# A change to a kernel

A Trainium2 kernel in Tile. Each change is traced through the code before it is run; then its result is given, and at the end why.

## The inputs

From the reference program:

~~~python
D_MODEL = 2048
BATCH = 1
SEQ = 256
DEPTH = 1
EPS = 1e-6
ROPE_THETA = 10000.0
Q_BLOCK = 128
MLA_HEADS = 8
MLA_Q_RANK = 768
MLA_KV_RANK = 512
MLA_NOPE = 128
MLA_ROPE = 64
MLA_V = 128
MLA_QK = MLA_NOPE + MLA_ROPE
DIFF_HEADS = 8
DIFF_HD = 64
DIFF_VD = 2 * DIFF_HD
PEER_HEADS = 8
PEER_NKEYS = 128
PEER_EXPERTS = PEER_NKEYS * PEER_NKEYS
PEER_QDIM = 256
PEER_HALF = PEER_QDIM // 2
PEER_TOPK = 16
PEER_CHUNK = 128
OFF_CQ = 0
OFF_CKV = OFF_CQ + MLA_Q_RANK
OFF_KR = OFF_CKV + MLA_KV_RANK
OFF_DQ = OFF_KR + MLA_ROPE
OFF_DK = OFF_DQ + DIFF_HEADS * 2 * DIFF_HD
OFF_DV = OFF_DK + DIFF_HEADS * 2 * DIFF_HD
OFF_GATE = OFF_DV + DIFF_HEADS * DIFF_VD
IN_COLS = OFF_GATE + 2 * D_MODEL
DEPTH_2 = 2
RET_HEADS = 4
RET_HEAD_DIM = D_MODEL // 2 // RET_HEADS
RET_WIDTH = RET_HEADS * RET_HEAD_DIM
CONV_WIDTH = D_MODEL - RET_WIDTH
CONV_K = 3
RET_CHUNK = 128
EVEN_IN = 4 * RET_WIDTH + 4 * CONV_WIDTH
ATTN_HEAD_DIM = 64
ATTN_Q_HEADS = D_MODEL // ATTN_HEAD_DIM
WINDOW = 128
def setup_inputs(seed=0):
    out = dict(first_inputs(seed))
    for name, value in second_inputs(seed + 1).items():
        if name != "x":
            out[name + "_2"] = value
    return out
def setup_inputs(seed=0):
    import zlib
    import numpy as np
    out = dict(_drawn_inputs(seed))
    spreads = {}
    factors = {'b_gate': 4.206,
     'g_cq': 5.305,
     'g_ckv': 3.95,
     'od_norm_w_2': 8.0,
     'od_q_norm_w_2': 8.0,
     'od_k_norm_w_2': 8.0,
     'od_sinks_2': 56.242}
    for name, (base, spread) in spreads.items():
        noise = np.random.default_rng([zlib.crc32(name.encode()), seed]).standard_normal(out[name].shape)
        drawn = base * np.exp(spread * noise) if base else spread * noise
        out[name] = __import__('jax').numpy.asarray(drawn.astype(out[name].dtype))
    for name, factor in factors.items():
        out[name] = (out[name] * factor).astype(out[name].dtype)
    return out
~~~

## The kernel

This version passes the check below. Parts that the changes do not touch are left out, as marked.

~~~python
import math
from collections import deque
from contextlib import ExitStack
import numpy as np
import concourse.bacc as bacc
import concourse.bass as bass
import concourse.tile as tile
from concourse import mybir
from concourse.bass_utils import run_bass_kernel_spmd
from concourse.masks import make_identity
F32 = mybir.dt.float32
F32R = mybir.dt.float32r
F16 = mybir.dt.float16
U32 = mybir.dt.uint32
AF = mybir.ActivationFunctionType
ALU = mybir.AluOpType
AX = mybir.AxisListType
PSUM = bass.MemoryType.PSUM
P = 128
T = 256
D = 2048
EPS = 1e-6
NEG = -1e30
LAMBDA_INIT = 0.8 - 0.6 * math.exp(-0.3 * 0)
GAINS = [("g_norm1", 16), ("g_cq", 6), ("g_ckv", 4), ("g_norm2", 16), ("g_final", 16),
         ("ev_norm", 16), ("od_norm", 16), ("g_subln", 1)]
GOFF = {}
_o = 0
for _n, _k in GAINS:
    GOFF[_n] = _o
    _o += _k
NGAIN = _o
LOOK = 3
VPE = 1024
class Builder:
    def __init__(self, tc, d, ctx):
        self.tc, self.nc, self.d, self.ctx = tc, tc.nc, d, ctx
        pool = lambda name, bufs, **kw: ctx.enter_context(tc.tile_pool(name=name, bufs=bufs, **kw))
        self.cst = pool("cst", 1)
        self.sl = pool("sl", 1)
        self.rawp = pool("rawp", 4)
        self.hip = pool("hip", 4)
        self.lop = pool("lop", 4)
        self.evp = pool("evp", 6)
        self.smp = pool("smp", 4)
        self.accp = pool("accp", 4, space=PSUM)
        self.trp = pool("trp", 2, space=PSUM)
        self.sdp = pool("sdp", 2, space=PSUM)
        self.queue = deque()
        self.hook = None
        self.tasks = []
        self.credit = 0.0
        self.now = 0
        self.seq = 0
        self.plan = []
        self.ready = {}
        self.nprep = 0
        self.ncons = 0
    def slot(self, tag, shape, dt=F32, name=None):
        return self.sl.tile(shape, dt, tag=tag, name=name or tag)
    def pair(self, tag, dt, name):
        t = self.slot(tag, [P, 32, T], dt, name=name)
        return t[:, 0:16], t[:, 16:32]
    def ev(self, shape=(P, 512), dt=F32):
        return self.evp.tile(list(shape), dt, tag="ev", name="ev")
    def at(self, shape=(P, 512), dt=F32):
        return self.atp.tile(list(shape), dt, tag="at", name="at")
    def acc(self):
        return self.accp.tile([P, 512], F32, tag="acc", name="acc")
    def tr(self):
        return self.trp.tile([P, 512], F32, tag="tr", name="tr")
    def sd(self):
        return self.sdp.tile([P, 512], F32, tag="sd", name="sd")
    def small(self, n, tag, dt=F32, bufs=None):
        return self.smp.tile([P, n], dt, tag=tag, name=tag, **({"bufs": bufs} if bufs else {}))
    def add_plan(self, w):
        nb, kc, _, kk, n = w.shape
        step = 2 if n <= 512 else 1
        for b in range(nb):
            for c in range(kc):
                for k0 in range(0, kk, step):
                    self.plan.append((w[b, c][:, k0:min(kk, k0 + step)], min(step, kk - k0), n))
    def prep(self, upto):
        nc = self.nc
        while self.nprep < min(upto, len(self.plan)):
            src, ks, n = self.plan[self.nprep]
            raw = self.rawp.tile([P, ks, n], F32, tag="raw", name="raw")
            nc.sync.dma_start(raw, src)
            hi = self.hip.tile([P, ks, n], F32R, tag="hi", name="hi")
            lo = self.lop.tile([P, ks, n], F32R, tag="lo", name="lo")
            nc.scalar.activation(hi, raw, AF.Copy)
            nc.vector.tensor_tensor(lo, raw, hi.bitcast(F32), op=ALU.subtract)
            self.ready[self.nprep] = [(hi[:, k], lo[:, k]) for k in range(ks)]
            self.nprep += 1
    def next_part(self):
        self.prep(self.ncons + 1 + LOOK)
        parts = self.ready.pop(self.ncons)
        self.ncons += 1
        return parts
    def spawn(self, gen, label=""):
        if gen is None:
            return
        self.seq += 1
        self.advance([gen, 0, self.seq, label, True], new=True)
    def later(self, fn, label=""):
        self.seq += 1
        self.queue.append((fn, self.seq, label))
    def advance(self, task, new=False):
        try:
            wait = next(task[0])
            task[1] = self.now + (wait or 1)
            if new:
                self.tasks.append(task)
        except StopIteration:
            if not new:
                self.tasks.remove(task)
    def tick(self, rate=0.0):
        self.now += 1
        for task in list(self.tasks):
            if task[1] <= self.now:
                self.advance(task)
        self.credit = min(self.credit + rate, 2.0)
        while self.credit >= 1.0 and self.queue:
            fn, seq, label = self.queue[0]
            if any(t[2] < seq and t[4] for t in self.tasks):
                break
            self.credit -= 1.0
            self.queue.popleft()
            self.advance([fn(), 0, seq, label, False], new=True)
    def settle(self):
        while any(t[4] for t in self.tasks):
            self.tick()
    def flush(self, label=None):
        busy = lambda: (any(label is None or t[3] == label for t in self.tasks)
                        or any(label is None or l == label for _, _, l in self.queue))
        while busy():
            self.tick(1.0)
    def dense(self, w, lhs, evac, rate=0.5):
        nc = self.nc
        nb, kc, _, kk, n = w.shape
        for b in range(nb):
            accs = [self.acc() for _ in range(2)]
            k = 0
            while k < kc * kk:
                if b == 0 and k >= (kc - 1) * kk:
                    self.settle()
                for wh, wl in self.next_part():
                    for t in range(2):
                        xh, xl = lhs(k, t)
                        o = accs[t][:, :n]
                        nc.tensor.matmul(o, xh, wh, start=(k == 0), stop=False)
                        nc.tensor.matmul(o, xh, wl, start=False, stop=False)
                        nc.tensor.matmul(o, xl, wh, start=False, stop=(k == kc * kk - 1))
                    k += 1
                self.tick(rate)
                if self.hook:
                    self.hook()
            for t in range(2):
                self.spawn(evac(b, t, accs[t][:, :n]))
# ... lines 160 to 173 left out
    def transpose4(self, row, n=4):
        ps = self.tr()
        for j in range(n):
            self.nc.tensor.transpose(ps[:, j * P:(j + 1) * P], row[:, j * P:(j + 1) * P], self.ident)
        return ps.rearrange("p (k t) -> p k t", t=P)[:, :n]
    def split_evac(self, ps, hi, lo, gain=None, scale=1.0, row_gain=None):
        nc = self.nc
        n = ps.shape[1]
# ... lines 182 to 192 left out
    def row_to_lhs(self, row, HI, LO, kt, t, n=4, gain=None, scale=1.0):
        ps = self.transpose4(row, n)
        s = slice(t * P, (t + 1) * P)
        self.split_evac(ps, HI[:, kt:kt + n, s], LO[:, kt:kt + n, s],
                        None if gain is None else gain[:, kt:kt + n], scale)
    def rope(self, u, H, half, cos, sin, out):
        nc = self.nc
        w = H * 2 * half
        v = lambda a: a.rearrange("p (h s d) -> p h s d", s=2, d=half)
        m1, m2 = self.at([P, w]), self.at([P, w])
        cb = cos.unsqueeze(1).to_broadcast([P, 2 * H, half])
        sb = sin.unsqueeze(1).to_broadcast([P, 2 * H, half])
        f = lambda a: a.rearrange("p (h d) -> p h d", d=half)
        nc.vector.tensor_tensor(f(m1), f(u), cb, op=ALU.mult)
        nc.vector.tensor_tensor(f(m2), f(u), sb, op=ALU.mult)
        self.rope_combine(m1, m2, half, out)
    def rope_combine(self, m1, m2, half, out):
        nc = self.nc
        v = lambda a: a.rearrange("p (h s d) -> p h s d", s=2, d=half)
        a, b = v(m1), v(m2)
        nc.vector.tensor_tensor(out[:, :, 0], a[:, :, 0], b[:, :, 1], op=ALU.subtract)
        nc.vector.tensor_tensor(out[:, :, 1], a[:, :, 1], b[:, :, 0], op=ALU.add)
    def softmax_bank(self, ps, nh, W, mask, scale, sink=None):
# ... lines 216 to 235 left out
        if sink is not None:
            es = self.small(nh, "sm_es")
            nc.vector.tensor_tensor(es, sink, nm, op=ALU.add)
            nc.scalar.activation(es, es, AF.Exp)
            nc.vector.tensor_tensor(sm, sm, es, op=ALU.add)
        rr = self.small(nh, "sm_r")
        nc.vector.reciprocal(rr, sm)
        return s, rr
    def p_transposed(self, p, n=4):
        flat = p.rearrange("p h w -> p (h w)")
        ps = self.tr()
        for j in range(n):
            self.nc.tensor.transpose(ps[:, j * P:(j + 1) * P], flat[:, j * P:(j + 1) * P], self.ident)
        pT = self.at([P, n, P])
        self.nc.scalar.activation(pT, ps.rearrange("p (k t) -> p k t", t=P)[:, :n], AF.Copy)
        return pT
    def load(self, tile_, src):
        self.nc.gpsimd.dma_start(tile_, src)
    def cload(self, name, shape, dt=F32, pool=None):
        t = (pool or self.cst).tile(shape, dt, tag=name, name=name)
        self.load(t, self.d[name])
        return t
    def bload(self, name, n, pool=None):
        t = (pool or self.cst).tile([P, n], F32, tag=name, name=name)
        self.load(t, self.d[name].to_broadcast([P, n]))
        return t
    def build(self):
        nc, d = self.nc, self.d
        for w in ("w_ckvq", "w_kr", "w_ukv", "w_uq", "w_dqkv", "w_gate", "w_oa", "w_out1", "w_qp"):
            if w == "w_oa":
                wa, wb = d["w_oa"], d["w_ob"]
                for b in range(4):
                    for ww in (wa, wb):
                        self.add_plan(ww[b:b + 1])
            else:
                self.add_plan(d[w])
        for w in ("ev_in", "ev_out", "od_in", "od_out"):
            self.add_plan(d[w])
        cst = self.cst
        self.mhalf = cst.tile([P, 8], F32, tag="mhalf", name="mhalf")
        nc.gpsimd.memset(self.mhalf, -0.5)
        self.ident = cst.tile([P, P], F32, tag="ident", name="ident")
        make_identity(nc, self.ident)
        wz = cst.tile([P, 512], F16, tag="wz", name="wz")
        nc.vector.memset(wz, 0.0)
        wp = self.sd()
        for _ in range(14):
            nc.tensor.matmul(wp, wz[:, :P], wz, start=True, stop=True)
        self.block1()
        self.peer()
        self.even()
        self.odd()
    def stat_sum(self, ss4, tag):
        out = self.cst.tile([P, 2], F32, tag=tag + "_ss", name=tag + "_ss")
        self.nc.vector.tensor_reduce(out, ss4, axis=AX.X, op=ALU.add)
        return out
    def block1(self):
        nc, d, cst = self.nc, self.d, self.cst
        ph = ExitStack()
        ppool = ph.enter_context(self.tc.tile_pool(name="ph1", bufs=1))
        self.atp = ph.enter_context(self.tc.tile_pool(name="at1", bufs=8))
        gains = cst.tile([P, NGAIN], F32, tag="gains", name="gains")
        nc.sync.dma_start(gains, d["gains"])
        G = lambda n: gains[:, GOFF[n]:GOFF[n] + dict(GAINS)[n]]
        self.G = G
        h1 = self.pair("A", F32R, "h1")
        h1h, h1l = h1
        xt_all = self.slot("B", [P, 16, T], name="xt")
# ... lines 304 to 313 left out
        ss1 = cst.tile([P, 2], F32, tag="ss1", name="ss1")
        xr = self.slot("D", [P, 2, D])
        nc.sync.dma_start(xr, d["x"])
        junk = self.slot("G", [P, 2, D], name="junk")
        for t in range(2):
            nc.scalar.activation(junk[:, t], xr[:, t], AF.Square, accum_out=ss1[:, t:t + 1])
        r1 = cst.tile([P, 2], F32, tag="r1", name="r1")
# ... lines 321 to 327 left out
        lq = ppool.tile([P, 4, 64], F32, tag="lq", name="lq")
        self.load(lq.rearrange("p a b -> p (a b)"), d["lambda_qk"].to_broadcast([P, 256]))
        lp = ppool.tile([P, 2, 64], F32, tag="lp", name="lp")
        lqv = lq.rearrange("p (a b) c -> p a b c", b=2)
        nc.vector.tensor_tensor(lp, lqv[:, :, 0], lqv[:, :, 1], op=ALU.mult)
        ls = ppool.tile([P, 2], F32, tag="ls", name="ls")
        nc.vector.tensor_reduce(ls, lp, axis=AX.X, op=ALU.add)
        nc.scalar.activation(ls, ls, AF.Exp)
        nlam = ppool.tile([P, 1], F32, tag="nlam", name="nlam")
# ... lines 337 to 341 left out
        cgain = cst.tile([P, 10], F32, tag="cgain", name="cgain")
        nc.vector.tensor_copy(cgain[:, 0:4], G("g_ckv"))
        nc.vector.tensor_copy(cgain[:, 4:10], G("g_cq"))
        ssl = cst.tile([P, 2, 3], F32, tag="ssl", name="ssl")
        rkv = cst.tile([P, 2], F32, tag="rkv", name="rkv")
        rq = cst.tile([P, 2], F32, tag="rq", name="rq")
# ... lines 348 to 351 left out
        def ev_lat(b, t, ps):
            row = self.ev()
            nc.scalar.activation(row, ps, AF.Copy, scale=r1[:, t:t + 1])
            j = self.ev()
            nc.scalar.activation(j, row, AF.Square, accum_out=ssl[:, t, b:b + 1])
            yield 2
            self.row_to_lhs(row, clh, cll, 4 * b, t, 4, cgain)
# ... lines 359 to 375 left out
        sq = cst.tile([P, 2], F32, tag="sq", name="sq")
        nc.vector.tensor_tensor(sq, ssl[:, :, 1], ssl[:, :, 2], op=ALU.add)
        self.rsqrt(rq, sq, 2, 768)
        def to_T(row, dst, n, t):
            tp = self.transpose4(row, n)
            nc.vector.tensor_copy(dst[:, :, t * P:(t + 1) * P], tp)
        def ev_ukv(b, t, ps):
            if b < 2:
                row = self.ev()
                nc.scalar.activation(row, ps, AF.Copy, scale=rkv[:, t:t + 1])
                yield 2
                to_T(row, knT[:, 4 * b:4 * b + 4], 4, t)
            else:
                nc.scalar.activation(vM[:, t, (b - 2) * 512:(b - 1) * 512], ps, AF.Copy, scale=rkv[:, t:t + 1])
        def ev_uq(b, t, ps):
            row = self.ev()
            nc.scalar.activation(row, ps, AF.Copy, scale=rq[:, t:t + 1])
            if b < 2:
                yield 2
                to_T(row, qnT[:, 4 * b:4 * b + 4], 4, t)
            else:
                rr = self.ev()
                self.rope(row, 8, 32, cos64[:, t], sin64[:, t],
                          rr.rearrange("p (h s d) -> p h s d", h=8, s=2))
                yield 2
                to_T(rr, qrT, 4, t)
# ... lines 402 to 405 left out
        def mla_unit(t, h0, nh):
            W = P * (t + 1)
# ... lines 408 to 435 left out
        dv = ppool.tile([P, 2, 1024], F32, tag="dv", name="dv")
        def ev_dqkv(b, t, ps):
            if b < 4:
                row = self.ev()
                nc.scalar.activation(row, ps, AF.Copy, scale=r1[:, t:t + 1])
                rr = self.ev()
                self.rope(row, 8, 32, cos64[:, t], sin64[:, t],
                          rr.rearrange("p (h s d) -> p h s d", h=8, s=2))
                yield 2
                to_T(rr, dqk[:, 4 * b:4 * b + 4], 4, t)
            else:
                nc.scalar.activation(dv[:, t, (b - 4) * 512:(b - 3) * 512], ps, AF.Copy, scale=r1[:, t:t + 1])
# ... lines 448 to 452 left out
        def diff_unit(t, h0, nh, first, last):
            W = P * (t + 1)
# ... lines 455 to 503 left out
        def ev_gate(b, t, ps):
            if t == 0:
                bg = ppool.tile([P, 512], F32, tag="bg", name="bg")
                self.load(bg, d["b_gate"][:, b * 512:(b + 1) * 512].to_broadcast([P, 512]))
                bgs[0] = bg
            dst = (ga if b < 4 else gb)[:, t, (b % 4) * 512:(b % 4 + 1) * 512]
            nc.vector.scalar_tensor_tensor(dst, ps, r1[:, t:t + 1], bgs[0], op0=ALU.mult, op1=ALU.add)
            nc.scalar.activation(dst, dst, AF.Tanh, scale=0.5)
# ... lines 512 to 514 left out
        oT = lambda o: (lambda k, t: (oTh[:, o + k, t * P:(t + 1) * P], oTl[:, o + k, t * P:(t + 1) * P]))
        xres = self.slot("D", [P, 2, D], name="xres")
        self.xres = xres
        self.load(xres, d["x"])
        for b in range(4):
            sl = slice(b * 512, (b + 1) * 512)
            def ev_a(_, t, ps, sl=sl):
                nc.vector.scalar_tensor_tensor(ga[:, t, sl], ga[:, t, sl], 1.0, ps, op0=ALU.add, op1=ALU.mult)
            def ev_b(_, t, ps, sl=sl, b=b):
                nc.vector.scalar_tensor_tensor(gb[:, t, sl], gb[:, t, sl], 1.0, ps, op0=ALU.add, op1=ALU.mult)
                nc.vector.tensor_tensor(ga[:, t, sl], ga[:, t, sl], gb[:, t, sl], op=ALU.add)
                yield 2
                self.row_to_lhs(ga[:, t, sl], mTh, mTl, 4 * b, t, 4, scale=0.5)
            self.dense(d["w_oa"][b:b + 1], oT(0), ev_a)
            self.dense(d["w_ob"][b:b + 1], oT(8), ev_b)
        h2h, h2l = self.pair("B", F32R, "h2")
        ss2 = cst.tile([P, 2, 4], F32, tag="ss2", name="ss2")
        def ev_out(b, t, ps):
            sl = slice(b * 512, (b + 1) * 512)
            nc.vector.tensor_tensor(xres[:, t, sl], ps, xres[:, t, sl], op=ALU.add)
            j = self.ev()
            nc.scalar.activation(j, xres[:, t, sl], AF.Square, accum_out=ss2[:, t, b:b + 1])
            yield 2
            self.row_to_lhs(xres[:, t, sl], h2h, h2l, 4 * b, t, 4, G("g_norm2"))
        mT = lambda k, t: (mTh[:, k, t * P:(t + 1) * P], mTl[:, k, t * P:(t + 1) * P])
        self.dense(d["w_out1"], mT, ev_out)
        self.h2 = lambda k, t: (h2h[:, k, t * P:(t + 1) * P], h2l[:, k, t * P:(t + 1) * P])
        s2 = self.stat_sum(ss2, "r2")
        self.r2 = cst.tile([P, 2], F32, tag="r2", name="r2")
        self.rsqrt(self.r2, s2, 2, D)
        ph.close()
    def peer(self):
        nc, d, cst = self.nc, self.d, self.cst
        ph = ExitStack()
        pp = ph.enter_context(self.tc.tile_pool(name="ph2", bufs=1))
        self.atp = ph.enter_context(self.tc.tile_pool(name="at2", bufs=3))
        dgp = ph.enter_context(self.tc.tile_pool(name="dgp", bufs=4))
        r2, xres = self.r2, self.xres
        sk = self.cload("skT", [P, 2, P], pool=pp)
        io = pp.tile([P, 16], F32, tag="io", name="io")
        nc.gpsimd.iota(io, [[1, 16]], base=0, channel_multiplier=0, allow_small_or_imprecise_dtypes=True)
        eidx = pp.tile([P, 2, P], U32, tag="eidx", name="eidx")
        gate = pp.tile([P, 2, P], F32, tag="gate", name="gate")
        dots = pp.tile([P, 2, P], F32, tag="dots", name="dots")
        wsl = pp.tile([P, 2, P], F32, tag="wsl", name="wsl")
        sc1 = pp.tile([P, 4, 512], F32, tag="sc1", name="sc1")
        hj = self.slot("A", [P, 8, D // 2], name="hj")
        hrow = hj[:, 0:4].rearrange("p (t a) c -> p t (a c)", t=2)
        gbc = hj[:, 4:6].rearrange("p a c -> p (a c)")
        junk = hj[:, 6].bitcast(F16)
        eq = hj[:, 7]
        nc.sync.dma_start(gbc, d["g_norm2"].to_broadcast([P, D]))
        for t in range(2):
            nc.vector.scalar_tensor_tensor(hrow[:, t], xres[:, t], r2[:, t:t + 1], gbc, op0=ALU.mult, op1=ALU.mult)
        gslot = self.slot("G", [P, 4, D], name="gslot")
        base = [gslot[:, i] for i in range(4)] + [gbc]
        free = deque(base)
        ready = [[0, 0], [0, 0]]
        def top16(vals, v, ix, tmp):
            nc.vector.max(v[:, 0:8], vals)
            nc.vector.max_index(ix[:, 0:8], v[:, 0:8], vals)
            nc.vector.match_replace(tmp, v[:, 0:8], vals, -3.0e38)
            nc.vector.max(v[:, 8:16], tmp)
            nc.vector.max_index(ix[:, 8:16], v[:, 8:16], tmp)
        def rt(n, tag, dt=F32):
            return pp.tile([P, n], dt, tag=tag, name=tag, bufs=2)
        def route(b, t, sc):
            sl = slice(32 * b, 32 * b + 32)
            V = rt(64, "rt_v").rearrange("p (h w s) -> p h w s", h=2, w=2)
            I = rt(64, "rt_i", U32).rearrange("p (h w s) -> p h w s", h=2, w=2)
            for j in range(4):
                tmp = self.at([P, P])
                top16(sc[:, j * P:(j + 1) * P], V[:, j // 2, j % 2], I[:, j // 2, j % 2], tmp)
                yield 1
            tab = rt(64, "rt_tab").rearrange("p (h w s) -> p h w s", h=2, w=2)
            nc.vector.tensor_copy(tab, I)
            nc.vector.tensor_scalar(tab[:, :, 0], tab[:, :, 0], float(P), None, op0=ALU.mult)
            cand = self.at([P, 2, 16, 16])
            nc.vector.tensor_tensor(cand, V[:, :, 0].unsqueeze(3).to_broadcast([P, 2, 16, 16]),
                                    V[:, :, 1].unsqueeze(2).to_broadcast([P, 2, 16, 16]), op=ALU.add)
            cs = rt(32, "rt_cs")
            ci = rt(32, "rt_ci", U32)
            for i in range(2):
                tmp = self.at([P, 256])
                s = slice(i * 16, (i + 1) * 16)
                top16(cand[:, i].rearrange("p a b -> p (a b)"), cs[:, s], ci[:, s], tmp)
                yield 1
            ab = rt(64, "rt_ab", U32).rearrange("p (k w) -> p k w", w=2)
            nc.vector.tensor_single_scalar(ab[:, :, 0], ci, 4, op=ALU.logical_shift_right)
            nc.vector.tensor_single_scalar(ab[:, :, 1], ci, 15, op=ALU.bitwise_and)
            f = rt(64, "rt_f").rearrange("p (k w) -> p k w", w=2)
            nc.vector.tensor_copy(f, ab)
            q = eq.rearrange("p (k w a) -> p k w a", w=2, a=16)
            nc.vector.tensor_tensor(q.rearrange("p k w a -> p (k w) a"),
                                    f.rearrange("p k w -> p (k w)").unsqueeze(2).to_broadcast([P, 64, 16]),
                                    io.unsqueeze(1).to_broadcast([P, 64, 16]), op=ALU.is_equal)
            yield 1
            q4 = eq.rearrange("p (h s a) -> p h s a", h=2, s=16)
            nc.vector.tensor_tensor(q4, q4, tab.rearrange("p h w s -> p h (w s)").unsqueeze(2).to_broadcast([P, 2, 16, 32]),
                                    op=ALU.mult)
            e = rt(32, "rt_e")
            nc.vector.tensor_reduce(e, eq.rearrange("p (k a) -> p k a", a=32), axis=AX.X, op=ALU.add)
            nc.vector.tensor_copy(eidx[:, t, sl], e)
            ready[t][0] = 32 * b + 32
            yield 1
            gv = gate[:, t, sl].rearrange("p (h s) -> p h s", s=16)
            c = cs.rearrange("p (h s) -> p h s", s=16)
            nc.vector.tensor_tensor(gv, c, c[:, :, 0:1].to_broadcast([P, 2, 16]), op=ALU.subtract)
            nc.scalar.activation(gate[:, t, sl], gate[:, t, sl], AF.Exp)
            s2 = self.small(2, "s2")
            nc.vector.tensor_reduce(s2, gv, axis=AX.X, op=ALU.add)
            nc.vector.reciprocal(s2, s2)
            nc.vector.tensor_tensor(gv, gv, s2.unsqueeze(2).to_broadcast([P, 2, 16]), op=ALU.mult)
            ready[t][1] = 32 * b + 32
        def ev_qp(b, t, ps):
            row = self.ev()
            nc.scalar.activation(row, ps, AF.Copy, scale=r2[:, t:t + 1])
            yield 1 + t
            tp = self.transpose4(row)
            qT = self.at([P, 4, P])
            nc.scalar.activation(qT, tp, AF.Copy)
            yield 1
            ps = self.sd()
            for j in range(4):
                nc.tensor.matmul(ps[:, j * P:(j + 1) * P], qT[:, j], sk[:, j % 2], start=True, stop=True)
            if t == 0:
                yield from route(b, t, ps)
            else:
                nc.scalar.activation(sc1[:, b], ps, AF.Copy)
        ss3 = cst.tile([P, 2, 4], F32, tag="ss3", name="ss3")
        fgain = cst.tile([P, 16], F32, tag="fgain", name="fgain")
        nc.vector.tensor_tensor(fgain, self.G("g_final"), self.G("ev_norm"), op=ALU.mult)
        self.h3 = []
        def after_v(b, t):
            h3 = self.h3[0]
            sl = slice(b * 512, (b + 1) * 512)
            j = self.ev()
            nc.scalar.activation(j, xres[:, t, sl], AF.Square, accum_out=ss3[:, t, b:b + 1])
            yield 2
            self.row_to_lhs(xres[:, t, sl], h3[:, t, 0], h3[:, t, 1], 4 * b, 0, 4, fgain)
        def gather(table, t, k):
            g = free.popleft()
            nc.gpsimd.indirect_dma_start(
                out=g, out_offset=None, in_=d[table],
                in_offset=bass.IndirectOffsetOnAxis(ap=eidx[:, t, k:k + 1], axis=0))
            return g
        todo = [(t, k) for t in range(2) for k in range(P)]
        st = {"issue": 0, "dot": 0, "acc": None, "prev": None}
        held = {}
        def can(i):
            return i < len(todo) and todo[i][1] < ready[todo[i][0]][0]
        def fill():
            while free and can(st["issue"] // 2):
                i, which = st["issue"] // 2, st["issue"] % 2
                held[i, which] = gather(("expert_u", "expert_v")[which], *todo[i])
                st["issue"] += 1
        def vsum(i, g):
            t, k = todo[i]
            w = wsl[:, t, k:k + 1]
            if k == 0:
                st["acc"] = [self.acc() for _ in range(2)]
            dg = dgp.tile([P, P], F32, tag="dg", name="dg")
            nc.scalar.activation(dg, self.ident, AF.Copy, scale=w)
            for n in range(2):
                nc.tensor.matmul(st["acc"][n], dg, g[:, n * 512:(n + 1) * 512], start=(k == 0), stop=(k == P - 1))
            nc.vector.scalar_tensor_tensor(xres[:, t, VPE:], g[:, VPE:], w, xres[:, t, VPE:], op0=ALU.mult, op1=ALU.add)
            free.append(g)
            if k == P - 1:
                if t == 0:
                    self.h3.append(self.slot("B", [P, 2, 2, 16, P], F32R, name="h3"))
                for n in range(2):
                    c = slice(n * 512, (n + 1) * 512)
                    nc.vector.tensor_tensor(xres[:, t, c], st["acc"][n], xres[:, t, c], op=ALU.add)
                for b in range(4):
                    self.spawn(after_v(b, t))
        def step():
            fill()
            i = st["dot"]
            if (i, 0) not in held:
                return
            t, k = todo[i]
            if k >= ready[t][1]:
                return
            gu = held.pop((i, 0))
            o = slice(k, k + 1)
            nc.vector.tensor_tensor_reduce(junk, gu, hrow[:, t], 1.0, 0.0, op0=ALU.mult, op1=ALU.add,
                                           accum_out=dots[:, t, o])
            nc.scalar.activation(wsl[:, t, o], dots[:, t, o], AF.Gelu_apprx_tanh)
            nc.scalar.activation(wsl[:, t, o], wsl[:, t, o], AF.Copy, scale=gate[:, t, o])
            free.append(gu)
            st["dot"] += 1
            if st["prev"] is not None:
                vsum(st["prev"], held.pop((st["prev"], 1)))
            st["prev"] = i
            fill()
        n = [0]
        def hook():
            n[0] += 1
            if n[0] % 2 == 0:
                step()
        self.hook = hook
        self.dense(d["w_qp"], self.h2, ev_qp, rate=0.0)
        self.hook = None
        late = [(b, 1) for b in range(4)]
        while st["dot"] < len(todo):
            if late and st["dot"] >= 20 and not any(x[3] == "late" for x in self.tasks) and ready[0][1] == P:
                b, t = late.pop(0)
                self.spawn(route(b, t, sc1[:, b]), "late")
            self.tick()
            step()
            if st["dot"] == len(todo) - 12:
                self.prep(self.ncons + 1 + LOOK)
        vsum(st["prev"], held.pop((st["prev"], 1)))
        self.flush()
        s3 = self.stat_sum(ss3, "r3")
        self.r3 = cst.tile([P, 2], F32, tag="r3", name="r3")
        self.rsqrt(self.r3, s3, 2, D)
        ph.close()
    def even(self):
        nc, d, cst = self.nc, self.d, self.cst
        ph = ExitStack()
        pp = ph.enter_context(self.tc.tile_pool(name="ph3", bufs=1))
        self.atp = ph.enter_context(self.tc.tile_pool(name="at3", bufs=5))
        xres = self.xres
        h3t = self.h3[0]
        gfj = self.slot("A", [P, 3, D], name="gfj")
        gf, junk = gfj[:, 0], gfj[:, 1:3]
        self.load(gf, d["g_final"].to_broadcast([P, D]))
        ssy = cst.tile([P, 2], F32, tag="ssy", name="ssy")
        for t in range(2):
            nc.vector.scalar_tensor_tensor(xres[:, t], xres[:, t], self.r3[:, t:t + 1], gf, op0=ALU.mult, op1=ALU.mult)
            nc.scalar.activation(junk[:, t], xres[:, t], AF.Square, accum_out=ssy[:, t:t + 1])
        ry = cst.tile([P, 2], F32, tag="ry", name="ry")
        rr = cst.tile([P, 2], F32, tag="rr", name="rr")
        rh = cst.tile([P, 2], F32, tag="rh", name="rh")
        self.rsqrt(ry, ssy, 2, D)
        nc.vector.tensor_tensor(rr, ry, self.r3, op=ALU.mult)
        nc.vector.tensor_scalar(rh, rr, 0.5, None, op0=ALU.mult)
        cos = self.cload("cos256", [P, 2, P], pool=pp)
        sin = self.cload("sin256", [P, 2, P], pool=pp)
        decT = self.cload("decT", [P, 4, P], pool=pp)
        qdec = self.cload("qdec", [P, 4, P], pool=pp)
        kdec = self.cload("kdec", [P, 4], pool=pp)
        cw = self.cload("convw", [P, 8, 3], pool=pp)
        qkv = self.slot("G", [P, 32, T], name="qkv")
        qT, kT = qkv[:, 0:8], qkv[:, 8:16]
        vs = qkv[:, 16:32].rearrange("p (a b) t -> p a (b t)", a=4)
        vr, sg = vs[:, 0:2], vs[:, 2:4]
        kd = pp.tile([P, 1024], F32, tag="kd", name="kd")
        zT = pp.tile([P, 4, T + 2], F32, tag="zT", name="zT")
# ... lines 765 to 767 left out
        def silu2(ps, t):
            th = self.ev()
            nc.scalar.activation(th, ps, AF.Tanh, scale=rh[:, t:t + 1])
            nc.vector.tensor_scalar(th, th, 1.0, None, op0=ALU.add)
            return th
# ... lines 773 to 823 left out
        def ev_in(b, t, ps):
# ... lines 825 to 848 left out
            else:
# ... lines 850 to 854 left out
                elif kind == 1:
# ... lines 856 to 860 left out
                    c = pp.tile([P, 4, P], F32, tag="cv", name="cv", bufs=2)
# ... lines 862 to 888 left out
        ss4 = cst.tile([P, 2, 4], F32, tag="ss4", name="ss4")
        def ev_out(b, t, ps):
            sl = slice(b * 512, (b + 1) * 512)
            nc.vector.tensor_tensor(xres[:, t, sl], ps, xres[:, t, sl], op=ALU.add)
            j = self.ev()
            nc.scalar.activation(j, xres[:, t, sl], AF.Square, accum_out=ss4[:, t, b:b + 1])
            yield 2
            self.row_to_lhs(xres[:, t, sl], h4h, h4l, 4 * b, t, 4, self.G("od_norm"))
# ... lines 897 to 900 left out
        self.r4 = cst.tile([P, 2], F32, tag="r4", name="r4")
        self.rsqrt(self.r4, s4, 2, D)
        ph.close()
    def odd(self):
        nc, d, cst = self.nc, self.d, self.cst
        ph = ExitStack()
        pp = ph.enter_context(self.tc.tile_pool(name="ph4", bufs=1))
        self.atp = ph.enter_context(self.tc.tile_pool(name="at4", bufs=9))
        xres, r4 = self.xres, self.r4
        rh = cst.tile([P, 2], F32, tag="rh4", name="rh4")
# ... lines 911 to 913 left out
        for n in ("q", "k"):
            w = self.bload(n + "_norm", 64, pool=pp)
            tb = pp.tile([P, 2, 2, 2, 32], F32, tag=n + "tab", name=n + "tab")
# ... lines 917 to 924 left out
        kT = pp.tile([P, 4, T], F32, tag="kTo", name="kTo")
        vo = pp.tile([P, 2, 256], F32, tag="vo", name="vo")
        masks = self.masks
        maskO = {0: masks[:, 1], 1: masks[:, 2:4].rearrange("p a b -> p (a b)")}
        qrs = pp.tile([P, 2, 32], F32, tag="qrs", name="qrs")
# ... lines 930 to 947 left out
        def att_unit(g, t, h0, nh):
            W = P * (t + 1)
# ... lines 950 to 1012 left out
        def ev_out(b, t, ps):
            sl = slice(b * 512, (b + 1) * 512)
            o = self.ev()
            nc.vector.tensor_tensor(o, ps, xres[:, t, sl], op=ALU.add)
            nc.sync.dma_start(d["out_0_dram"][t * P:(t + 1) * P, sl], o)
        oT = lambda k, t: (oh[:, k, t * P:(t + 1) * P], ol[:, k, t * P:(t + 1) * P])
        self.dense(d["od_out"], oT, ev_out)
        ph.close()
def pack(w, n=512, kk=4):
    k, m = w.shape
    kc = k // (P * kk)
    return np.ascontiguousarray(w.reshape(kc, kk, P, m // n, n).transpose(3, 0, 2, 1, 4))
def chan(a):
    return np.ascontiguousarray(a.reshape(-1, P).T)
def consts():
    f = np.float32
    out = {}
    pos = np.arange(T, dtype=f)
    for d, key in ((64, "64"), (256, "256")):
        inv = (f(10000.0) ** (-np.arange(0, d, 2, dtype=f) / f(d))).astype(f)
        ang = (pos[:, None] * inv[None, :]).astype(f)
        lay = lambda a: np.ascontiguousarray(a.astype(f).reshape(2, P, d // 2).transpose(1, 0, 2))
        out["cos" + key] = lay(np.cos(ang))
        out["sin" + key] = lay(np.sin(ang))
# ... lines 1037 to 1040 left out
    lg = np.log(1.0 - 2.0 ** (-5.0 - np.arange(4)))
    diff = (i[None, :] - i[:, None]).astype(np.float64)
    dec = np.where(diff[:, None, :] >= 0, np.exp(lg[None, :, None] * np.maximum(diff[:, None, :], 0)), 0.0)
    out["decT"] = np.ascontiguousarray((dec / 16.0).astype(f))
    out["qdec"] = np.ascontiguousarray(np.broadcast_to(np.exp(lg[:, None] * (i[None, :] + 1.0)), (P, 4, P)).astype(f))
    out["kdec"] = np.ascontiguousarray((np.exp(lg[None, :] * (127.0 - i[:, None])) / 16.0).astype(f))
    return out
def arrange(a):
    a = {k: np.asarray(v) for k, v in a.items()}
    x = a["x"][0]
    o = {}
    o["xT"] = np.ascontiguousarray(x.T.reshape(16, P, T).transpose(1, 0, 2))
    o["x"] = np.ascontiguousarray(x.reshape(2, P, D).transpose(1, 0, 2))
    o["gains"] = np.concatenate([chan(a["g_norm1"][0]), chan(a["g_cq"][0]), chan(a["g_ckv"][0]), chan(a["g_norm2"][0]),
                                 chan(a["g_final"]), chan(a["ev_norm_w_2"][0]), chan(a["od_norm_w_2"][0]),
                                 chan(a["g_subln"][0])], axis=1)
    w = a["w_in"][0]
    cq, ckv, kr, rest = 768, 512, 64, 1344
    o["w_ckvq"] = pack(np.concatenate([w[:, cq:cq + ckv], w[:, :512]], 1))
    o["w_kr"] = pack(np.concatenate([w[:, 512:768], w[:, 1280:1344]], 1), n=320)
    o["w_dqkv"] = pack(w[:, rest:rest + 3072])
    o["w_gate"] = pack(w[:, rest + 3072:])
    uq = a["w_uq"][0].reshape(768, 8, 192)
    o["w_uq"] = pack(np.concatenate([uq[:, :, :128].reshape(768, 1024), uq[:, :, 128:].reshape(768, 512)], 1), kk=3)
    ukv = a["w_ukv"][0].reshape(512, 8, 256)
    o["w_ukv"] = pack(np.concatenate([ukv[:, :, :128].reshape(512, 1024), ukv[:, :, 128:].reshape(512, 1024)], 1))
    o["w_oa"] = pack(a["w_o_mla"][0])
    o["w_ob"] = pack(a["w_o_diff"][0])
    o["w_out1"] = pack(a["w_out"][0])
    o["w_qp"] = pack(a["w_q_peer"][0])
    o["skT"] = np.ascontiguousarray(a["sub_keys"][0].transpose(2, 0, 1))
    o["expert_u"] = a["expert_u"][0]
    o["expert_v"] = a["expert_v"][0]
    o["g_norm2"] = a["g_norm2"][0][None]
    e = a["ev_w_in_2"][0]
    cols = [np.arange(i * 1024, (i + 1) * 1024) for i in (0, 1, 2, 3)]
    for h in range(2):
        for i in (6, 5, 4, 7):
            cols.append(np.arange(i * 1024 + h * 512, i * 1024 + (h + 1) * 512))
    o["ev_in"] = pack(e[:, np.concatenate(cols)])
    o["ev_out"] = pack(a["ev_w_out_2"][0])
    o["convw"] = np.ascontiguousarray(a["ev_conv_w_2"][0].reshape(3, 8, P).transpose(2, 1, 0))
    e = a["od_w_in_2"][0]
    o["od_in"] = pack(np.concatenate([e[:, 2048:2560], e[:, :2048], e[:, 2560:]], 1))
    o["od_out"] = pack(a["od_w_out_2"][0])
    o["b_gate"] = a["b_gate"][0][None]
    o["lambda_qk"] = a["lambda_qk"][0].reshape(1, 256)
    o["g_final"] = a["g_final"][None]
    o["q_norm"] = a["od_q_norm_w_2"]
    o["k_norm"] = a["od_k_norm_w_2"]
    o["sinks"] = a["od_sinks_2"]
    o.update(consts())
    return {k: np.ascontiguousarray(v) for k, v in o.items()}
def build(ins):
    nc = bacc.Bacc("TRN2", target_bir_lowering=False, num_devices=1)
    d = {n: nc.dram_tensor(n, v.shape, mybir.dt.from_np(v.dtype), kind="ExternalInput").ap() for n, v in ins.items()}
    d["out_0_dram"] = nc.dram_tensor("out_0_dram", [T, D], F32, kind="ExternalOutput").ap()
    with tile.TileContext(nc) as tc, ExitStack() as ctx:
        Builder(tc, d, ctx).build()
    return nc
def kernel(**inputs):
    ins = arrange(inputs)
    nc = build(ins)
    r = run_bass_kernel_spmd(nc, [ins], core_ids=[0])
    return np.asarray(r.results[0]["out_0_dram"]).reshape(1, T, D)
~~~

## The check

Each version is built for the chip and then run in the instruction-level simulator with its race detector on. The run must end, and the outputs must be finite and agree with the reference within bounds. A version can fail by a data race, a semaphore race, a deadlock, NaN or inf, wrong values, a read of memory that it has not written, or a refusal by the build. The simulator fills memory that was never written with NaN and refuses most reads of bytes that still belong to an earlier tile. Tile gives a tile its slot at its first write; tiles of one tag take their slots in the order in which the code first writes them, while other ready work may be reordered; a deadlock over slots is found when the kernel is built.

## Change 1, to the kernel above

~~~diff
--- before.py
+++ after.py
@@ -31,7 +31,7 @@
     _o += _k
 NGAIN = _o
 LOOK = 3
-VPE = 1024
+VLAG = 36
 class Builder:
     def __init__(self, tc, d, ctx):
         self.tc, self.nc, self.d, self.ctx = tc, tc.nc, d, ctx
@@ -39,8 +39,7 @@
         self.cst = pool("cst", 1)
         self.sl = pool("sl", 1)
         self.rawp = pool("rawp", 4)
-        self.hip = pool("hip", 4)
-        self.lop = pool("lop", 4)
+        self.hlp = pool("hlp", 4)
         self.evp = pool("evp", 6)
         self.smp = pool("smp", 4)
         self.accp = pool("accp", 4, space=PSUM)
@@ -86,8 +85,8 @@
             src, ks, n = self.plan[self.nprep]
             raw = self.rawp.tile([P, ks, n], F32, tag="raw", name="raw")
             nc.sync.dma_start(raw, src)
-            hi = self.hip.tile([P, ks, n], F32R, tag="hi", name="hi")
-            lo = self.lop.tile([P, ks, n], F32R, tag="lo", name="lo")
+            hl = self.hlp.tile([P, 2, ks, n], F32R, tag="hl", name="hl")
+            hi, lo = hl[:, 0], hl[:, 1]
             nc.scalar.activation(hi, raw, AF.Copy)
             nc.vector.tensor_tensor(lo, raw, hi.bitcast(F32), op=ALU.subtract)
             self.ready[self.nprep] = [(hi[:, k], lo[:, k]) for k in range(ks)]
@@ -548,16 +547,18 @@
         ph = ExitStack()
         pp = ph.enter_context(self.tc.tile_pool(name="ph2", bufs=1))
         self.atp = ph.enter_context(self.tc.tile_pool(name="at2", bufs=3))
-        dgp = ph.enter_context(self.tc.tile_pool(name="dgp", bufs=4))
         r2, xres = self.r2, self.xres
         sk = self.cload("skT", [P, 2, P], pool=pp)
+        vmask = self.cload("vmask", [P, 8, 32], pool=pp)
         io = pp.tile([P, 16], F32, tag="io", name="io")
         nc.gpsimd.iota(io, [[1, 16]], base=0, channel_multiplier=0, allow_small_or_imprecise_dtypes=True)
         eidx = pp.tile([P, 2, P], U32, tag="eidx", name="eidx")
+        eidv = pp.tile([P, 2, P], U32, tag="eidv", name="eidv")
         gate = pp.tile([P, 2, P], F32, tag="gate", name="gate")
         dots = pp.tile([P, 2, P], F32, tag="dots", name="dots")
-        wsl = pp.tile([P, 2, P], F32, tag="wsl", name="wsl")
-        sc1 = pp.tile([P, 4, 512], F32, tag="sc1", name="sc1")
+        ef = pp.tile([P, 2, P], F32, tag="ef", name="ef")
+        nc.vector.memset(dots, 0.0)
+        nc.vector.memset(ef, 0.0)
         hj = self.slot("A", [P, 8, D // 2], name="hj")
         hrow = hj[:, 0:4].rearrange("p (t a) c -> p t (a c)", t=2)
         gbc = hj[:, 4:6].rearrange("p a c -> p (a c)")
@@ -567,9 +568,9 @@
         for t in range(2):
             nc.vector.scalar_tensor_tensor(hrow[:, t], xres[:, t], r2[:, t:t + 1], gbc, op0=ALU.mult, op1=ALU.mult)
         gslot = self.slot("G", [P, 4, D], name="gslot")
-        base = [gslot[:, i] for i in range(4)] + [gbc]
-        free = deque(base)
-        ready = [[0, 0], [0, 0]]
+        sc1 = gslot[:, 3].rearrange("p (b c) -> p b c", b=4)
+        free = deque([(gslot[:, i], False) for i in range(3)] + [(gbc, False)])
+        ready = [0, 0]
         def top16(vals, v, ix, tmp):
             nc.vector.max(v[:, 0:8], vals)
             nc.vector.max_index(ix[:, 0:8], v[:, 0:8], vals)
@@ -578,6 +579,12 @@
             nc.vector.max_index(ix[:, 8:16], v[:, 8:16], tmp)
         def rt(n, tag, dt=F32):
             return pp.tile([P, n], dt, tag=tag, name=tag, bufs=2)
+        def spread(dst, src, b, copy):
+            tp = self.tr()
+            nc.tensor.transpose(tp[:, :P], src, self.ident)
+            tv = tp[32 * b:32 * b + 32, :P].rearrange("p (i m) -> p m i", m=4)
+            for m in range(4):
+                copy(dst[32 * m:32 * m + 32], tv[:, m])
         def route(b, t, sc):
             sl = slice(32 * b, 32 * b + 32)
             V = rt(64, "rt_v").rearrange("p (h w s) -> p h w s", h=2, w=2)
@@ -612,20 +619,19 @@
             q4 = eq.rearrange("p (h s a) -> p h s a", h=2, s=16)
             nc.vector.tensor_tensor(q4, q4, tab.rearrange("p h w s -> p h (w s)").unsqueeze(2).to_broadcast([P, 2, 16, 32]),
                                     op=ALU.mult)
-            e = rt(32, "rt_e")
-            nc.vector.tensor_reduce(e, eq.rearrange("p (k a) -> p k a", a=32), axis=AX.X, op=ALU.add)
-            nc.vector.tensor_copy(eidx[:, t, sl], e)
-            ready[t][0] = 32 * b + 32
+            nc.vector.tensor_reduce(ef[:, t, sl], eq.rearrange("p (k a) -> p k a", a=32), axis=AX.X, op=ALU.add)
+            nc.vector.tensor_copy(eidx[:, t, sl], ef[:, t, sl])
             yield 1
             gv = gate[:, t, sl].rearrange("p (h s) -> p h s", s=16)
             c = cs.rearrange("p (h s) -> p h s", s=16)
             nc.vector.tensor_tensor(gv, c, c[:, :, 0:1].to_broadcast([P, 2, 16]), op=ALU.subtract)
             nc.scalar.activation(gate[:, t, sl], gate[:, t, sl], AF.Exp)
+            spread(eidv[:, t, sl], ef[:, t], b, nc.vector.tensor_copy)
             s2 = self.small(2, "s2")
             nc.vector.tensor_reduce(s2, gv, axis=AX.X, op=ALU.add)
             nc.vector.reciprocal(s2, s2)
             nc.vector.tensor_tensor(gv, gv, s2.unsqueeze(2).to_broadcast([P, 2, 16]), op=ALU.mult)
-            ready[t][1] = 32 * b + 32
+            ready[t] = 32 * b + 32
         def ev_qp(b, t, ps):
             row = self.ev()
             nc.scalar.activation(row, ps, AF.Copy, scale=r2[:, t:t + 1])
@@ -652,61 +658,90 @@
             nc.scalar.activation(j, xres[:, t, sl], AF.Square, accum_out=ss3[:, t, b:b + 1])
             yield 2
             self.row_to_lhs(xres[:, t, sl], h3[:, t, 0], h3[:, t, 1], 4 * b, 0, 4, fgain)
-        def gather(table, t, k):
-            g = free.popleft()
-            nc.gpsimd.indirect_dma_start(
-                out=g, out_offset=None, in_=d[table],
-                in_offset=bass.IndirectOffsetOnAxis(ap=eidx[:, t, k:k + 1], axis=0))
-            return g
-        todo = [(t, k) for t in range(2) for k in range(P)]
-        st = {"issue": 0, "dot": 0, "acc": None, "prev": None}
-        held = {}
-        def can(i):
-            return i < len(todo) and todo[i][1] < ready[todo[i][0]][0]
+        seq = []
+        for j in range(256 + VLAG):
+            if j < 256:
+                seq.append(("u", j))
+            if j >= VLAG:
+                seq.append(("v", j - VLAG))
+        st = {"issue": 0, "use": 0, "acc": None, "keep": True}
+        held, lws, pair = {}, {}, []
+        def vpos(v):
+            t, b, r = v // P, v // 32 % 4, v % 32
+            return t, b, r // 4, r % 4
         def fill():
-            while free and can(st["issue"] // 2):
-                i, which = st["issue"] // 2, st["issue"] % 2
-                held[i, which] = gather(("expert_u", "expert_v")[which], *todo[i])
+            while free and st["issue"] < len(seq):
+                kind, j = seq[st["issue"]]
+                if kind == "u":
+                    t, k = j // P, j % P
+                    if k >= ready[t]:
+                        return
+                    table, ix = "expert_u", eidx[:, t, k:k + 1]
+                else:
+                    t, b, i, q = vpos(j)
+                    c = 32 * b + 8 * q + i
+                    table, ix = "expert_v", eidv[:, t, c:c + 1]
+                g = free.popleft()
+                nc.gpsimd.indirect_dma_start(out=g[0], out_offset=None, in_=d[table],
+                                             in_offset=bass.IndirectOffsetOnAxis(ap=ix, axis=0))
+                held[kind, j] = g
                 st["issue"] += 1
-        def vsum(i, g):
-            t, k = todo[i]
-            w = wsl[:, t, k:k + 1]
-            if k == 0:
-                st["acc"] = [self.acc() for _ in range(2)]
-            dg = dgp.tile([P, P], F32, tag="dg", name="dg")
-            nc.scalar.activation(dg, self.ident, AF.Copy, scale=w)
-            for n in range(2):
-                nc.tensor.matmul(st["acc"][n], dg, g[:, n * 512:(n + 1) * 512], start=(k == 0), stop=(k == P - 1))
-            nc.vector.scalar_tensor_tensor(xres[:, t, VPE:], g[:, VPE:], w, xres[:, t, VPE:], op0=ALU.mult, op1=ALU.add)
-            free.append(g)
-            if k == P - 1:
+        def give(g):
+            if st["keep"] or not g[1]:
+                free.append(g)
+        def weights(t, b):
+            sl = slice(32 * b, 32 * b + 32)
+            nc.scalar.activation(dots[:, t, sl], dots[:, t, sl], AF.Gelu_apprx_tanh)
+            nc.vector.tensor_tensor(dots[:, t, sl], dots[:, t, sl], gate[:, t, sl], op=ALU.mult)
+            yield 1
+            wT = self.small(32, "wT", bufs=2)
+            spread(wT, dots[:, t], b, lambda o, i: nc.scalar.activation(o, i, AF.Copy))
+            lw = pp.tile([P, 4, 8, 32], F32, tag="lw", name="lw", bufs=2)
+            nc.vector.tensor_tensor(lw, vmask.unsqueeze(1).to_broadcast([P, 4, 8, 32]),
+                                    wT.rearrange("p (g i) -> p g i", g=4).unsqueeze(3).to_broadcast([P, 4, 8, 32]), op=ALU.mult)
+            lws[t, b] = lw
+        def use_u(j):
+            t, k = j // P, j % P
+            g = held.pop(("u", j))
+            nc.vector.tensor_tensor_reduce(junk, g[0], hrow[:, t], 1.0, 0.0, op0=ALU.mult, op1=ALU.add,
+                                           accum_out=dots[:, t, k:k + 1])
+            give(g)
+            if k % 32 == 31:
+                self.spawn(weights(t, k // 32))
+        def use_v(v):
+            pair.append(v)
+            if len(pair) < 2:
+                return
+            gs = [held.pop(("v", x)) for x in pair]
+            if v % P == 1:
+                st["acc"] = [self.acc() for _ in range(4)]
+            for n in range(4):
+                for x, g in zip(pair, gs):
+                    t, b, i, q = vpos(x)
+                    nc.tensor.matmul(st["acc"][n][32 * q:32 * q + 32], lws[t, b][:, q, i], g[0][:, n * 512:(n + 1) * 512],
+                                     start=(x % P < 4), stop=(x % P >= P - 4))
+            pair.clear()
+            for g in gs:
+                give(g)
+            if v % P == P - 1:
+                t = v // P
                 if t == 0:
                     self.h3.append(self.slot("B", [P, 2, 2, 16, P], F32R, name="h3"))
-                for n in range(2):
+                for n in range(4):
                     c = slice(n * 512, (n + 1) * 512)
                     nc.vector.tensor_tensor(xres[:, t, c], st["acc"][n], xres[:, t, c], op=ALU.add)
-                for b in range(4):
-                    self.spawn(after_v(b, t))
+                    self.spawn(after_v(n, t))
         def step():
             fill()
-            i = st["dot"]
-            if (i, 0) not in held:
-                return
-            t, k = todo[i]
-            if k >= ready[t][1]:
-                return
-            gu = held.pop((i, 0))
-            o = slice(k, k + 1)
-            nc.vector.tensor_tensor_reduce(junk, gu, hrow[:, t], 1.0, 0.0, op0=ALU.mult, op1=ALU.add,
-                                           accum_out=dots[:, t, o])
-            nc.scalar.activation(wsl[:, t, o], dots[:, t, o], AF.Gelu_apprx_tanh)
-            nc.scalar.activation(wsl[:, t, o], wsl[:, t, o], AF.Copy, scale=gate[:, t, o])
-            free.append(gu)
-            st["dot"] += 1
-            if st["prev"] is not None:
-                vsum(st["prev"], held.pop((st["prev"], 1)))
-            st["prev"] = i
-            fill()
+            while st["use"] < len(seq):
+                kind, j = seq[st["use"]]
+                if (kind, j) not in held or (kind == "v" and vpos(j)[:2] not in lws):
+                    return
+                (use_u if kind == "u" else use_v)(j)
+                st["use"] += 1
+                fill()
+                if kind == "v" or j < VLAG:
+                    return
         n = [0]
         def hook():
             n[0] += 1
@@ -715,16 +750,23 @@
         self.hook = hook
         self.dense(d["w_qp"], self.h2, ev_qp, rate=0.0)
         self.hook = None
-        late = [(b, 1) for b in range(4)]
-        while st["dot"] < len(todo):
-            if late and st["dot"] >= 20 and not any(x[3] == "late" for x in self.tasks) and ready[0][1] == P:
-                b, t = late.pop(0)
-                self.spawn(route(b, t, sc1[:, b]), "late")
+        for _ in range(4):
+            free.append((self.hlp.tile([P, D], F32, tag="hl", name="hg"), True))
+        late = [0, 1, 2, 3]
+        while st["use"] < len(seq):
+            if st["use"] >= 20 and ready[0] == P and not any(x[3] == "late" for x in self.tasks):
+                if late:
+                    b = late.pop(0)
+                    self.spawn(route(b, 1, sc1[:, b]), "late")
+                elif ready[1] == P and sc1 is not None:
+                    free.append((gslot[:, 3], False))
+                    sc1 = None
             self.tick()
             step()
-            if st["dot"] == len(todo) - 12:
+            if st["use"] == len(seq) - 14:
+                st["keep"] = False
+            if st["use"] == len(seq) - 4:
                 self.prep(self.ncons + 1 + LOOK)
-        vsum(st["prev"], held.pop((st["prev"], 1)))
         self.flush()
         s3 = self.stat_sum(ss3, "r3")
         self.r3 = cst.tile([P, 2], F32, tag="r3", name="r3")
@@ -1044,6 +1086,11 @@
     out["decT"] = np.ascontiguousarray((dec / 16.0).astype(f))
     out["qdec"] = np.ascontiguousarray(np.broadcast_to(np.exp(lg[:, None] * (i[None, :] + 1.0)), (P, 4, P)).astype(f))
     out["kdec"] = np.ascontiguousarray((np.exp(lg[None, :] * (127.0 - i[:, None])) / 16.0).astype(f))
+    vm = np.zeros((4, 32, 8, 32), f)
+    for m in range(4):
+        for i_ in range(8):
+            vm[m, :, i_, 4 * i_ + m] = 1.0
+    out["vmask"] = vm.reshape(P, 8, 32)
     return out
 def arrange(a):
     a = {k: np.asarray(v) for k, v in a.items()}
~~~

### Trace

1. The hunks, in order.
   - Constants: `VPE` goes and `VLAG = 36` comes.
   - Pools: `hip` and `lop` (4 slots each) become `hlp`, tag `hl`, 4 slots.
   - `prep`: one `[P, 2, ks, n]` F32R tile, with `hi` and `lo` as its halves.
   - `peer` setup: `dgp`, `wsl` and the pool tile `sc1` go. `vmask`, `eidv` and `ef` come, with memsets of `dots` and `ef`. `sc1` becomes a view of `gslot[:, 3]`, and `free` starts with 4 buffers.
   - `spread`: a PE transpose into tag `tr` and four 32-partition copies.
   - `route`: fills `ef`, `eidx` and `eidv`; `ready` has one number per t.
   - Gather and use: `seq` of u and v items, `weights`, `use_u`, and `use_v` with four accs.
   - Main loop: four extra gather buffers from `self.hlp.tile([P, D], F32, tag="hl", name="hg")`, a flag `keep`, and a late `prep`.
   - `consts`: adds `vmask`.

2. Space. Per partition, two 4 KiB tiles times 4 become one 8 KiB tile times 4, the same 32 KiB. An `hg` tile is 2048 x 4 = 8 KiB, equal to the slot. In `peer`, removed: `dgp` 2048, `wsl` 1024, `sc1` 8192, `rt_e` 256, total 11520 bytes. Added: `vmask` 1024, `eidv` 1024, `ef` 1024, `lw` 2 x 4096, `wT` 2 x 128, total 11520. The sum is unchanged. PSUM stays at 4 + 2 + 2 banks.

3. Does `spread` place the right values? `tp[k, token]` is read at partitions 32b..32b+31, with token = 4i + m. So `dst[32m + k', i]` holds token 4i + m, expert 32b + k'. For v = 5: r = 5, i = 1, q = 1, c = 8 + 1 = 9, so the tokens are 36 + m = 32·1 + 4·1 + m. The mask has `vm[m, :, i_, 4 * i_ + m] = 1.0`, giving output rows 4..7 of quadrant 1. `wT` split as (g i) puts column 9 at g = 1, i = 1. They agree. For v = 127: b = 3, i = 7, q = 3, c = 96 + 24 + 7 = 127, which is column 31 of its block, tokens 124..127, also right.

4. Does the transpose meet unwritten bytes? It takes all 128 columns of `ef[:, t]` or `dots[:, t]`. `nc.vector.memset(dots, 0.0)` and the one for `ef` write them first. `vmask` reaches `d` through `o.update(consts())` and is loaded by `cload`. The copies read PSUM on VectorE or ScalarE and write 4-byte SBUF elements; no two-SBUF-input operation with different start quadrants appears.

5. Do the four column groups destroy each other's sums? `start=(x % P < 4)` is true for x = 0, 1, 2, 3, which have q = 0, 1, 2, 3. The Trainium skill's PSUM page says that the first matmul's clear covers the bank times the quadrants it writes. Each quadrant gets one start in each of its four banks. `stop` falls on 124..127, again one per quadrant. This closes as correct accumulation.

6. Accs during `dense(d["w_qp"])`. There are 4 blocks of 4 x 2 = 8 parts, so 32 hooks and 16 steps. No index is ready in block 0, so at most 12 u items are used. v 0 follows u 36, so `st["acc"]` is not asked for while the dense pair is live. For t = 1 the four new tiles wait only for the four `tensor_tensor` reads into `xres`.

7. Index readiness for v: `fill` has no test for v. v 0 stands after u 36, whose issue needs `ready[0]` > 36, thus 64, set after block 0's `spread`. v 32 stands after u 68, which needs 96. v 220..255 stand after u 255, so every block is ready. `lw` with 2 slots: block 2's tile is first written after u 95, while v 31 is used right after u 67. That closes too.

8. `sc1` in `gslot[:, 3]`: it is written by `ev_qp` for t = 1 about three ticks after each block, and the t = 0 route takes about ten, so `ready[0] == P` comes later. The slice joins `free` only when `late` is empty, no late task runs, and `ready[1] == P`. The gather's write comes after all score reads in code order.

9. Now the `hl` slots. Who holds them when `hg` is asked for? `next_part` runs `self.prep(self.ncons + 1 + LOOK)` before `self.ncons += 1`. Let N be the plan index of the first part after `w_qp`, i.e. the first of `ev_in`, which `build` has already put in the plan. At the last call `ncons` = N - 1, so prep goes up to N + 3, exclusive. Parts N, N+1 and N+2 have been given `hl` tiles and their `nc.scalar.activation(hi, raw, AF.Copy)` has been issued. Nothing in the shown `dense` or `prep` stops the prefetch at the end of `w_qp`.

10. Three of four slots are thus written and unread when the loop `for _ in range(4): free.append((self.hlp.tile([P, D], ...), True))` runs. The first gather into `hg0` takes the fourth slot, after part N-1 is read. The gather into `hg1` is its first write and needs a free slot of the tag, so one of the four holders must be released: `hg0`, which is kept for reuse, or a prepared part, of which part N is read first.

11. When is part N released? Its readers are the matmuls from the next `next_part`, in `even()`, on `ev_in`. Could they go ahead of the rest of `peer`? Lines 825 to 888 are partly left out, but `even` takes its activation from `h3t = self.h3[0]`, whose tile is created only in `use_v` at v = 127, and `after_v` fills it from `xres` after the acc sums. Nothing else in `peer` calls `next_part` or pops `ready`.

12. Is `hg1` surely used before that? `free` is a FIFO: the initial four buffers cycle, and the four `hg` entries are appended after the dense. With 512 gathers to issue, every entry is popped within the first rounds, `hg1` among them. `give` keeps them while `keep` is true. The gather's rows feed `dots` or the acc matmuls of t = 0, then `xres`, then `h3`.

13. The circle: gather into `hg1` waits for the release of part N; part N's matmuls wait for `h3`; `h3` waits for sums that need the gather. Reordering cannot break it, since each edge is data or slot reuse. Even one extra slot would not serve, as four `hg` plus three prepared parts make 7 against 4. The late `prep` adds an eighth request, and `st["keep"] = False` only stops reuse of the `hg` tiles at the end, too late.

14. Weighing. Index layout, accumulation flags, masks, initial values and space all close. The one fault is the slot cycle on tag `hl`, certain on every schedule and met while Tile assigns slots at build, before any value is computed. The forecast is a deadlock.

Verdict before the run: it deadlocks (chance of passing: 5 in 100).

### Result

The version deadlocked.

~~~text
DeadlockException: Deadlock detected!
Tile gfj_9383 (needed by I-9384, InstDMACopy from kernel.py::252) is waiting for a slot of tag 'A' of pool 'sl' (bufs=1); all of that tag's slots are held by hj_5123.
Tile hg_6020 (needed by I-6038, InstDMACopy from kernel.py::685) is waiting for a slot of tag 'hl' of pool 'hlp' (bufs=4); all of that tag's slots are held by hg_6019, hl_5933, hl_5967, hl_5990.
Tile raw_9486 (needed by I-9487, InstDMACopy from kernel.py::87) is waiting for a slot of tag 'raw' (without tag= or offset=, a tile's tag is its name) of pool 'rawp' (bufs=4); all of that tag's slots are held by raw_9294, raw_9435, raw_9452, raw_9469.
If the tiles on a line above must be live at the same time, raise bufs= for their tag or give some of them another tag.
  line 1150, in kernel: nc = build(ins)
  line 1145, in build: with tile.TileContext(nc) as tc, ExitStack() as ctx:
~~~

## Trying a fix

Steps 9 to 13 found it. In the `hl` line, hl_5933, hl_5967 and hl_5990 are the prefetched N to N+2, hg_6019 is `hg0`, and hg_6020 is the waiting `hg1`. The `gfj_9383` and `raw_9486` lines follow. Prefetch must stop at `w_qp`'s end until the late `prep`.

~~~diff
--- before.py
+++ after.py
@@ -56,4 +56,5 @@
         self.nprep = 0
         self.ncons = 0
+        self.cap = 1 << 30
     def slot(self, tag, shape, dt=F32, name=None):
         return self.sl.tile(shape, dt, tag=tag, name=name or tag)
@@ -82,5 +83,5 @@
     def prep(self, upto):
         nc = self.nc
-        while self.nprep < min(upto, len(self.plan)):
+        while self.nprep < min(upto, len(self.plan), self.cap):
             src, ks, n = self.plan[self.nprep]
             raw = self.rawp.tile([P, ks, n], F32, tag="raw", name="raw")
@@ -749,5 +750,8 @@
                 step()
         self.hook = hook
+        nb, kc, _, kk, _ = d["w_qp"].shape
+        self.cap = self.ncons + nb * kc * kk // 2
         self.dense(d["w_qp"], self.h2, ev_qp, rate=0.0)
+        self.cap = 1 << 30
         self.hook = None
         for _ in range(4):
~~~

The cap is `ncons` + 32, exactly the plan entries of `w_qp`, so its matmuls release all four `hl` slots before the `hg` tiles need them. The late `prep` then asks for four tiles; by then every `hg` has its slot, and their last readers depend on no later weights. No space is added. The remaining risk is a fault in the new transposes, column-group matmuls or masks that the build deadlock hid; steps 3 to 8 make that unlikely. Chance of passing: 85 in 100.

The patched version passed the check.

The pass confirms that stopping prefetch at the end of `w_qp` breaks the circle on tag `hl`, and that the late `prep` can follow the `hg` tiles; no hunk was tested alone, and the patched version was not run on a chip. The patch cures the fault and keeps every part of the change. The "must" before the patch is too strict: by the count of step 13, borrowing one `hg` tile instead of four would also break this circle, but that was not tried. It gives up preparing the first three `ev_in` parts ahead of the gathers: all four now wait for the late `prep`.

## Why change 1 failed

The deciding rule is the stated behaviour of Tile: a slot is given at a tile's first write, and in code order within a tag. A tile prepared early therefore keeps its slot until its readers have run, and here those readers came after the phase that borrowed the tag.

Before the change, `prep` alone wrote the tags `hi` and `lo`, and the gathers used only `gslot` and `gbc`. Three parts prepared ahead could then wait through `peer` without blocking it.

The trace in hindsight. Steps 9 to 13 decided it, and they hold. Step 11 leaned on `even`, whose `dense` call is left out; the `gfj` line agrees that `even` was waiting behind `peer`. The first run could not settle the doubts closed in steps 3 to 8 (index layout, accumulation flags, `sc1` reuse), since the deadlock came at build. The patched version keeps those lines unchanged and passes the check, which bears them out together, though none was tested alone.

To carry over. When a phase borrows slots from a tag that a prefetcher also fills, count what the prefetcher has already written at the phase's start and find who releases it. If the reader comes only after the phase ends, the prefetched tiles plus the borrowed tiles that are live at the same time must fit in `bufs`.
